# A change to a kernel

A Trainium2 kernel in raw Bass. Each change is traced through the code before it is run; then its result is given, and at the end why.

## The inputs

From the reference program:

~~~python
D_MODEL = 1024
BATCH = 1
SEQ = 256
DEPTH = 2
CTX_LEN = 256
GRID_W = 64
N_MIXERS = 2
N_HEADS = 8
HEAD_DIM = 64
V_DIM = 2 * HEAD_DIM
QK_WIDTH = N_HEADS * 2 * HEAD_DIM
V_WIDTH = N_HEADS * V_DIM
ROPE_THETA = 10000.0
ROPE_PAIRS = HEAD_DIM // 4
N_FOURIER_GROUPS = 4
FOURIER_GROUP = D_MODEL // N_FOURIER_GROUPS
D_FF = 2816
N_MOD = 9
Q_BLOCK = 128
EPS = 1e-6
N_ATTN_LAYERS = (DEPTH + N_MIXERS - 1) // N_MIXERS
N_FOURIER_LAYERS = DEPTH // N_MIXERS
DEPTH_2 = 1
CHUNK = 64
SB_BLOCK = 128
SB_HEADS = 8
SB_HEAD_DIM = 64
SB_WIDTH = SB_HEADS * SB_HEAD_DIM
RET_HEADS = 8
RET_QK_DIM = 64
RET_V_DIM = 128
RET_QK_WIDTH = RET_HEADS * RET_QK_DIM
RET_V_WIDTH = RET_HEADS * RET_V_DIM
IN_COLS = 3 * SB_WIDTH + 2 * RET_QK_WIDTH + 2 * RET_V_WIDTH
N_BRANCHES = 2
ROPE_BASE = 10000.0
N_GROUPS = 4
EXPERTS_PER_GROUP = 4
N_EXPERTS = N_GROUPS * EXPERTS_PER_GROUP
TOP_K_IN_GROUP = 2
D_FF_EXPERT = 512
_drawn_inputs = setup_inputs
def setup_inputs(seed=0):
    out = dict(first_inputs(seed))
    for name, value in second_inputs(seed + 1).items():
        if name != "x":
            out[name + "_2"] = value
    return out
def setup_inputs(seed=0):
    import zlib
    import numpy as np
    out = dict(_drawn_inputs(seed))
    spreads = {}
    factors = {'attn_q_g': 3.68,
     'attn_k_g': 4.026,
     'attn_lam_q1': 3.816,
     'attn_lam_k1': 5.071,
     'attn_lam_q2': 3.929,
     'attn_lam_k2': 8.0,
     'norm_mix_g_2': 2.679,
     'b_gate_2': 6.304,
     'ret_norm_g_2': 5.062,
     'norm_ffn_g_2': 3.184,
     'b_group_router_2': 4.149,
     'b_expert_router_2': 4.061,
     'norm_final_g_2': 2.841}
    for name, (base, spread) in spreads.items():
        noise = np.random.default_rng([zlib.crc32(name.encode()), seed]).standard_normal(out[name].shape)
        drawn = base * np.exp(spread * noise) if base else spread * noise
        out[name] = __import__('jax').numpy.asarray(drawn.astype(out[name].dtype))
    for name, factor in factors.items():
        out[name] = (out[name] * factor).astype(out[name].dtype)
    return out
~~~

## The kernel

This version passes the check below. Parts that the changes do not touch are left out, as marked.

~~~python
from contextlib import ExitStack
import numpy as np
import concourse.bass as bass
from concourse import mybir
F32 = mybir.dt.float32
F32R = mybir.dt.float32r
ALU = mybir.AluOpType
ACT = mybir.ActivationFunctionType
AX_X = mybir.AxisListType.X
P = 128
D = 1024
KD = D // P
# ... lines 13 to 26 left out
MOD_FIRST = 3 * D // MOD_W
# ... lines 28 to 137 left out
        at, n = CONST[name]
# ... lines 139 to 154 left out
    before = (i[:, None] < i[None, :]).astype(np.float32)
# ... lines 156 to 214 left out
def stream():
    def ffn(name):
        for t, size in enumerate(THIRDS):
# ... lines 218 to 238 left out
    yield "wout", 2, KD
def build(nc, t, out):
    ph = phases()
# ... lines 242 to 245 left out
    with ExitStack() as ctx:
# ... lines 247 to 317 left out
        x_rstd = [sb(f"x_rstd{i}", 4 * BOTH, at=at) for i, at in enumerate((region, region + 4 * KD * BOTH))]
# ... lines 319 to 351 left out
        A.at = modw_at
# ... lines 353 to 406 left out
        landed = [sem(f"landed{u}") for u in range(U)]
# ... lines 408 to 415 left out
        slot_landed = [sem(f"slot_landed{m}") for m in range(MOD_FIRST)]
# ... lines 417 to 434 left out
        in_x = slot_landed[MOD_NEED:MOD_FIRST]
# ... lines 436 to 446 left out
        moe_hi = sem("moe_hi")
        moe_lo = sem("moe_lo")
        moe_used = sem("moe_used")
# ... lines 450 to 469 left out
        def ring(hi_, i):
            j = i % RING
            if j < U:
                return (hi if hi_ else lo)[:, j * SLOT:(j + 1) * SLOT]
            at = (j - U + (0 if hi_ else 2)) * SLOT
            return ring_lo[:, at:at + SLOT]
        def raw_slab(i):
            j = i % RAWS
            return (raw if j < U else raw_more)[:, j % U * SLOT:(j % U + 1) * SLOT]
# ... lines 479 to 485 left out
            first = up_at(t + 1) + (PAIR_UP if t + 1 < PAIRS else 0)
            return first + 2 * c + 1 - b if t == MIXED else first + (0 if b else DOWN_SLABS) + c
        def small(t, b):
            return b == 1 and t < IN_GROUP
        def rank_of(t, b):
            return ((0, 3), (1, 2))[t // IN_GROUP][b]
        def turn_of(t, b):
            if t >= IN_GROUP:
                return (t - MIXED + ONE_BLOCK) % IN_GROUP
            return (t - QUARTERED + ONE_BLOCK) % IN_GROUP if b else t
        def blocks_in(t, b):
            if t == ONE_BLOCK and b == 0:
                return (0,)
            if t == MIXED:
                return () if b else (MIX,)
            if t == QUARTERED and b:
                return (QUART,)
            return (((0, 1), (SMALL,)), ((2,), (3,)))[t // IN_GROUP][b]
        def blocks_before(t):
            return 3 * min(t, IN_GROUP) + 2 * max(t - IN_GROUP, 0) - (1 if t > ONE_BLOCK else 0) - (1 if t > MIXED else 0)
        def lows_before(t):
            return 2 * t - (1 if t > ONE_BLOCK else 0) - (2 if t > MIXED else 0)
        def silu_order(t):
            return blocks_in(t, 0) + blocks_in(t, 1)
        def turned_with(t, b):
            return blocks_in(t, b)[::-1]
        def turn_order(t):
            return turned_with(t, 0) + turned_with(t, 1)
        WHOLE = [up_index(t, c, 1) for t in range(IN_GROUP) for c in range(UP_SLABS)] + [down_index(t, c, 1) for t in range(IN_GROUP) for c in range(DOWN_SLABS)]
        WHOLE += [up_index(MIXED, c, b) for c in range(UP_SLABS) for b in range(2)] + [down_index(MIXED, c, b) for c in range(DOWN_SLABS) for b in range(2)]
# ... lines 516 to 522 stand in the diff
        UP_BANK = {0: 2, 1: 0, 2: 2, 3: 3, SMALL: 3, MIX: 2, QUART: 3}
        Y_BANK = {0: 4, 1: 6, 2: 4, 3: 6, SMALL: 1}
        Y_ORDER = (0, 1, 3, 2)
        def side(b):
            return 0 if b == MIX else b % 2
        def mix_rows(b):
            return slice(0, HALF) if b else slice(HALF, P)
        def chunk_of(q):
            return q // 2 + 2 * (q % 2)
        def gate_of(b):
            if b == QUART:
                return bank(3, P)
            return bank(3, SEQ) if b == SMALL else bank(GATE_BANK[b])
        def up_of(b):
            if b == QUART:
                return bank(3, P, SEQ)
            return bank(3, SEQ, SEQ) if b == SMALL else bank(UP_BANK[b])
        def turned_of(b):
            if b == QUART:
                return bank(3, P)
            return bank(3, SEQ) if b == SMALL else bank(UP_BANK[b])
        def sg_of(b):
            if b == QUART:
                return sg_small[:, 0:P]
            return sg_small[:, :] if b == SMALL else sg[:, side(b) * 512:(side(b) + 1) * 512]
        def hf_of(b):
            if b == QUART:
                return hf_small[:, 0:P]
            return hf_small[:, :] if b == SMALL else hf[:, side(b) * 512:(side(b) + 1) * 512]
        def mh_of(n, t, b):
# ... lines 553 to 582 left out
        def row_unit(m):
            if m < MOD_FIRST:
                return 0, m, mod_early[m], slot_landed[m], 16 if m < MOD_NEED else 32
            j = m - MOD_FIRST
            dst = mod_gap[j] if j < 4 else modw[:, (j - 4) * KD * MOD_W:(j - 3) * KD * MOD_W]
            return 1, MOD_UNITS - MOD_LATE + j, dst, slot_landed[j], 32
# ... lines 589 to 669 left out
        S = {}
# ... lines 671 to 674 left out
        for name in ("lo_ahead", "in_lam", "v_done", "qk_summed", "in_dft", "in_dec0", "in_dec1", "ro_scaled", "in_router", "router_scaled",
# ... lines 676 to 685 left out
                     "g_ps", "g_hi", "g_lo", "m_silu", "m_hidden", "m_turned", "mh_hi_done", "mh_lo_done",
# ... lines 687 to 708 left out
        def _(sp):
            def mod_unit(l, m, dst, landed_):
                sp.dma_start(dst.rearrange("p (k n) -> p k n", k=KD), k128(t["w_mod"][l])[:, :, bass.ds(m * MOD_W, MOD_W)]).then_inc(landed_, 16)
            def slab(r, u, nk, src, first=False):
                if not first:
                    sp.wait_ge(lo_ready, U * (r - 1) + u + 1)
                sp.dma_start(raw[:, u * SLOT:u * SLOT + nk * P].rearrange("p (k n) -> p k n", k=nk), src).then_inc(landed[u], 16)
# ... lines 716 to 719 left out
            def first_unit(m):
                mod_unit(0, UNIT_ORDER[m], mod_early[m][:, :], slot_landed[m])
            for i, src in enumerate((t["ctx"], t["x"])):
# ... lines 723 to 778 left out
            def ffn(name, w_gu, w_d, mods=False, ahead=None):
                at = 0
                for th, size in enumerate(THIRDS):
# ... lines 782 to 830 left out
            for i, name in enumerate(("attn_lam_q1", "attn_lam_k1", "attn_lam_q2", "attn_lam_k2")):
# ... lines 832 to 835 left out
            def waves(th):
                if th == 1:
                    sp.wait_ge(evacuated, 4 * ph["l0f2.up0"][0])
                    sp.dma_start(dft[:, :], t["dft"]).then_inc(S["in_dft"], 16)
# ... lines 840 to 843 left out
            for dst, src in ((hhi, edge_hi), (hlo, edge_lo)):
                sp.dma_start(edge_rows(dst).bitcast(F32), src[:, :].bitcast(F32)).then_inc(S["in_dft"], 16)
# ... lines 846 to 858 left out
                return after
            sp.wait_ge(evacuated, 4 * ph["sbq"][0])
            decay_load(0)
            decay_load(1)
            sp.dma_start(wr[:, :].rearrange("p (k n) -> p k n", k=KD)[:, :, 0:4], k128(t["w_group_router_2"][0])).then_inc(S["in_router"], 16)
            sp.dma_start(wr[:, :].rearrange("p (k n) -> p k n", k=KD)[:, :, 4:20], k128(t["w_expert_router_2"][0])).then_inc(S["in_router"], 16)
            sp.dma_start(rbias[:, 0:4], t["b_group_router_2"][0:1, :].to_broadcast([P, 4])).then_inc(S["in_router"], 16)
            sp.dma_start(rbias[:, 4:20], t["b_expert_router_2"][0:1, :].to_broadcast([P, 16])).then_inc(S["in_router"], 16)
            plain("gates", t["w_gate_2"][0], 0, after=decays("gates"))
            plain("sbout", t["w_sb_out_2"][0], 0, 4, after=decays("sbout"))
            plain("rg", w, 28, after=decays("rg"))
            plain("retout", t["w_ret_out_2"][0], 0)
            plain("wout", t["w_out_2"][0], 0)
            sp.wait_ge(S["mix_lo"], KD)
            sp.dma_start(slot_rows[:, :], t["slot_rows"]).then_inc(S["in_router"], 16)
            sp.dma_start(gfin[:, :], t["norm_final_g_2"].rearrange("(a n) -> a n", a=1).to_broadcast([P, D])).then_inc(S["in_router"], 16)
            sp.wait_ge(slab_done, U * (ph["wout"][0] + 2))
            experts = {}
            def expert_at(t_, b, ready):
                p = IN_GROUP * rank_of(t_, b) + turn_of(t_, b)
                sp.wait_ge(S["rt_order"], ready)
                experts[t_, b] = sp.value_load(order[0:1, p:p + 1], min_val=0, max_val=N_GROUPS * IN_GROUP - 1)
            def expert_rows(w, t_, b):
                return w[0].rearrange("e (k p) n -> p e k n", p=P)[:, bass.ds(experts[t_, b], 1)]
            def moe_slab(i, src):
                if i - RAWS in split_no:
                    sp.wait_ge(moe_lo, parts_through(i - RAWS))
                elif i >= RAWS:
                    sp.wait_ge(moe_used, i - RAWS + 1)
# ... lines 888 to 896 stand in the diff
                moe_slab(down_index(t_, c, b), expert_rows(t["w_exp_down_2"], t_, b)[:, :, c].rearrange("p a n -> p (a n)"))
            for t_ in range(PAIRS):
                if t_ == MIXED:
                    for b in range(2):
                        expert_at(t_, b, 2)
                    for c in range(UP_SLABS):
                        for b in range(2):
                            up_load(t_, c, b)
                for half in range(0 if t_ == MIXED else 2):
                    for b in range(2):
                        if half == 0:
                            expert_at(t_, b, 2 if t_ or b else 1)
                        for c in range(4 * half, 4 * half + 4):
                            up_load(t_, c, b)
                if t_ - 1 == MIXED:
                    for c in range(DOWN_SLABS):
                        for b in (1, 0):
                            down_load(t_ - 1, c, b)
                elif t_:
                    for b in (1, 0):
                        for c in range(DOWN_SLABS):
                            down_load(t_ - 1, c, b)
            for b in (1, 0):
                for c in range(DOWN_SLABS):
                    down_load(PAIRS - 1, c, b)
            sp.wait_ge(S["fin_out"], 1)
            sp.dma_start(out[0, 0:P, :], out_t[:, 0:D]).then_inc(out_done, 16)
            sp.wait_ge(out_done, 32)
        @block.scalar
        def _(act):
# ... lines 927 to 931 left out
            def split_hi(r, u, nk, wait_done=True):
                act.wait_ge(landed[u], 16 * r + 16)
                if wait_done:
                    act.wait_ge(slab_done, U * (r - 1) + u + 1)
                nc.scalar.activation(hi[:, u * SLOT:u * SLOT + nk * P], raw[:, u * SLOT:u * SLOT + nk * P], ACT.Copy).then_inc(hi_ready, 1)
# ... lines 937 to 964 left out
            def mod_scale(r, u, lowest):
# ... lines 966 to 968 left out
                for k in range(MOD_SCALED):
                    at = (u * KD + k) * MOD_W
                    ins = nc.scalar.activation(modw[:, at:at + MOD_W], modw[:, at:at + MOD_W], ACT.Copy, scale=csil[:, k:k + 1])
                ins.then_inc(mod_scaled, 1)
            def row_copy(batch):
# ... lines 974 to 979 left out
                nc.scalar.activation(row_buffer(batch), bank(BATCH_BANK[batch], MOD_W), ACT.Copy).then_inc(mod_rows_copied, 1)
            def hidden_pair(r, p, T, j, split0, split1, part=None):
# ... lines 982 to 985 left out
                nc.scalar.activation(chunk(hhi, j, part=part or tok(T)), hf[:, p * BOTH:p * BOTH + T], ACT.Copy).then_inc(hhi_ready, 1)
                split1()
            def late_hi(late, k):
                s, gain, set_ = late
                if s == FOURIER_NORM:
                    nc.scalar.activation(xf[:, k * SEQ:(k + 1) * SEQ], chunk(xs, k, part=X_COLS), ACT.Copy, scale=gain(k)).then_inc(S["xf_ready"], 1)
                    return
                if k == 0 and set_ is not None:
                    nc.scalar.activation(shift_column(0), shift_of(*set_), ACT.Copy)
                nc.scalar.activation(chunk(nhi, k, part=X_COLS), chunk(xs, k, part=X_COLS), ACT.Copy, scale=gain(k)).then_inc(nhi_ready, 1)
            def hidden_pair_late(r, p, h, j, split0, split1):
# ... lines 997 to 1000 left out
                nc.scalar.activation(chunk(hhi, j, part=H_COLS), hf[:, p * BOTH:p * BOTH + SEQ], ACT.Copy).then_inc(hhi_ready, 1)
# ... lines 1002 to 1009 left out
            def ffn(name, T, squares=None, mods=False, late=None, norm=None):
                for th, size in enumerate(THIRDS):
# ... lines 1012 to 1077 left out
            for i, junk in enumerate((sq, nt, sg, hf)):
# ... lines 1079 to 1146 left out
            def keep_v(c, half):
# ... lines 1148 to 1152 left out
                nc.scalar.activation(dst, bank(half).rearrange("p (t n) -> p t n", t=2), ACT.Copy).then_inc(evacuated, 1)
# ... lines 1154 to 1165 left out
            def turned_copy(n):
# ... lines 1167 to 1171 left out
                nc.scalar.activation(dst, bank(weight_bank(n)).rearrange("p (k n) -> p k n", k=4), ACT.Copy).then_inc(S["at_copied"], 1)
# ... lines 1173 to 1179 left out
            def o_hi(h):
                act.wait_ge(S["on_turned"], h + 1)
                nc.scalar.activation(chunk(nhi, h, part=slice(0, SEQ)), bank(TURN_BANK[h % TILES], SEQ), ACT.Copy, scale=gqk[:, 0:1]).then_inc(S["on_hi"], 1)
# ... lines 1183 to 1222 left out
            for g in range(FOURIER_GROUPS):
                act.wait_ge(S["y_done"], 2 * g + 1)
                nc.scalar.activation(spectrum(g, 0), bank(SPEC_BANK[g][0], SPEC_W), ACT.Copy, scale=rstd[:, 0:1]).then_inc(S["y_copied"], 1)
            def freq_hi(g, n):
                act.wait_ge(S["f_done"], n)
                nc.scalar.activation(frequencies(hhi, g), bank(FREQ_BANK[g], SEQ + 1), ACT.Copy).then_inc(S["f_hi"], 1)
                act.wait_ge(S["f_hi"], 2 * g + 1)
                nc.scalar.activation(chunk(hhi, FOURIER_GROUPS + g, part=H_COLS)[0:P - 1], turned_tokens(hhi, g), ACT.Copy).then_inc(S["f_hi"], 1)
# ... lines 1231 to 1233 left out
            nc.scalar.activation(edge_hi[:, :], bank(EDGE_BANK, SEQ, 0, slice(0, FOURIER_GROUPS)), ACT.Copy).then_inc(S["y_copied"], 1)
# ... lines 1235 to 1240 left out
            def rows_hi(k):
                act.wait_ge(nt_ready, scaled_before(6) + k + 1)
                nc.scalar.activation(chunk(nhi, k, part=slice(0, SEQ)), nt[:, (k % 2) * BOTH:(k % 2) * BOTH + SEQ], ACT.Copy).then_inc(nhi_ready, 1)
# ... lines 1244 to 1246 left out
            def beside(T):
                for c in range(4):
                    if T == SBO_AT[c]:
                        act.wait_ge(S["sbo_done"], c + 1)
                        nc.scalar.activation(chunk(nhi, c, part=X_COLS), bank(6, SEQ), ACT.Copy).then_inc(S["sb_hi"], 1)
# ... lines 1252 to 1284 left out
            def ret_hi(h):
                act.wait_ge(S["mix_full"], h + 1)
                nc.scalar.activation(chunk(nhi, h, part=X_COLS), yr[:, h * SEQ:(h + 1) * SEQ], ACT.Copy).then_inc(S["ro_hi"], 1)
# ... lines 1288 to 1291 left out
            def mix_hi(c):
                act.wait_ge(S["gate_raw"], c + 1)
                nc.scalar.activation(chunk(nhi, c, part=slice(0, SEQ)), gates[:, c * SEQ:(c + 1) * SEQ], ACT.Copy).then_inc(S["mix_hi"], 1)
            plain("retout", side=mix_hi)
            plain("wout")
            nc.scalar.activation(rootc[:, :], epsc[:, :], ACT.Sqrt)
            for q in range(4):
                act.wait_ge(S["xt_turned"], q + 1)
                for h in range(2):
                    nc.scalar.activation((hf, sg)[q // 2][:, (2 * q % 4 + h) * SEQ:(2 * q % 4 + h + 1) * SEQ].rearrange("p (k f) -> p k f", k=2), turned_pair(q)[:, :, h], ACT.Square,
                                         accum_out=tn("ss", 8)[:, 2 * q + h:2 * q + h + 1]).then_inc(S["xt_sq"], 1)
                nc.scalar.activation(token_pair(uhi, q), turned_pair(q), ACT.Copy).then_inc(S["xt_hi"], 1)
            act.wait_ge(var_ready, 15)
            act.wait_ge(S["xt_sq"], 8)
            for h in range(2):
                root = nc.scalar.activation(tn("inv", 2)[:, h:h + 1], tn("ss", 8)[:, 6 + h:7 + h], ACT.Sqrt, bias=tn("mean", 2)[:, h:h + 1], scale=1.0 / D)
            root.then_inc(rstd_ready, 1)
            for h in range(2):
                act.wait_ge(S["rt_max"], h + 1)
                nc.scalar.activation(tn("e", 8)[:, 4 * h:4 * h + 4], lg[:, 20 * h:20 * h + 4], ACT.Exp, bias=tn("negm", 2)[:, h:h + 1],
                                     accum_out=tn("sum", 2)[:, h:h + 1]).then_inc(S["rt_exp"], 1)
            def gather_hi(k, first):
                act.wait_ge(S["g_ps"], (0 if first else KD) + k + 1)
                at = k * XG_SLOTS + (0 if first else SLOTS_FIRST)
                if not first:
                    nc.scalar.activation(xg_small[:, k * HALF:(k + 1) * HALF], bank(4 + k % 4, HALF, SEQ), ACT.Copy, scale=col("norm_ffn", k))
                nc.scalar.activation(xghi[:, at:at + SEQ], bank(first_bank(k) if first else 4 + k % 4, SEQ), ACT.Copy, scale=col("norm_ffn", k)).then_inc(S["g_hi"], 1)
            def silu(t_, blocks, used):
                act.wait_ge(moe_used, used)
                for b in blocks:
                    if t_:
                        act.wait_ge(S["m_hidden"], blocks_before(t_))
                    else:
                        act.wait_ge(S["ws_ready"], 1)
                    if b in (MIX, QUART):
                        act.wait_ge(S["g_lo"], 2 * KD + 1)
                    nc.scalar.activation(sg_of(b), gate_of(b), ACT.Silu, scale=wslot[:, 5 * b + 4:5 * b + 5]).then_inc(S["m_silu"], 1)
            def hidden_hi(t_, blocks):
                for b in blocks:
# ... lines 1331 to 1342 stand in the diff
                q = split_no[i]
                act.wait_ge(slot_landed[i % RAWS], 16 * (i // RAWS + 3))
                if q >= RING:
                    act.wait_ge(moe_used, SPLIT[q - RING] + 1)
                nc.scalar.activation(ring(True, q), raw_slab(i), ACT.Copy).then_inc(moe_hi, 1)
            def y_hi(t_, b):
                act.wait_ge(moe_used, down_index(t_, DOWN_SLABS - 1, 0 if b in blocks_in(t_, 0) else 1) + 1)
                for n in range(2):
                    at = side(b) * D + n * 512
# ... lines 1352 to 1362 stand in the diff
            nc.scalar.activation(tn("e2", 2), tn("d", 2), ACT.Exp).then_inc(S["rt_e2"], 1)
            def moe_step(t_, m):
                if t_ == 0 and m == 10:
                    for k in range(KD):
                        gather_hi(k, False)
                    silu(0, (0, 1), up_index(0, 3, 0) + 1)
                if t_ == 0 and m == 12:
                    silu(0, (SMALL,), up_index(0, 3, 1) + 1)
                if t_ == 1 and m == 4:
                    hidden_hi(0, (1, 0))
                if t_ == 1 and m == 5:
                    hidden_hi(0, (SMALL,))
                if t_ >= 2 and m < 2:
                    hidden_hi(t_ - 1, turned_with(t_ - 1, m))
                if t_ == IN_GROUP + 1 and m == 5:
                    for b in blocks_in(0, 0):
                        y_hi(IN_GROUP - 1, b)
                if t_ == MIXED:
                    if m == 8:
                        silu(t_, (MIX,), up_index(t_, 3, 1) + 1)
                elif 0 < t_ < PAIRS and m in (10, 14):
                    b = (m - 10) // 4
                    silu(t_, blocks_in(t_, b), up_index(t_, 3, b) + 1)
            for t_ in range(PAIRS + 1):
                for m in range((PAIR_UP if t_ < PAIRS else 0) + (PAIR_DOWN if t_ else 0)):
                    if t_ == 0 and m < 4:
                        continue
                    moe_step(t_, m)
                    moe_split_hi(up_at(t_) + m)
            nc.scalar.activation(rootc[:, :], epsc[:, :], ACT.Sqrt)
            y_hi(PAIRS - 1, 3)
            for n in range(2):
                act.wait_ge(moe_used, down_index(PAIRS - 1, DOWN_SLABS - 1, 0) + n)
                nc.scalar.activation(uhi[:, n * 512:(n + 1) * 512], bank(Y_BANK[2] + n), ACT.Copy).then_inc(S["yo_hi"], 1)
# ... lines 1397 to 1405 left out
            nc.scalar.activation(out_t[:, D:2 * D], out_t[:, D:2 * D], ACT.Copy, scale=tn("rstd", 2)[:, 1:2]).then_inc(rstd_ready, 1)
# ... lines 1407 to 1409 left out
        def _(dve):
# ... lines 1411 to 1416 left out
            def split_lo(r, u, nk):
                dve.wait_ge(hi_ready, U * r + u + 1)
                s = slice(u * SLOT, u * SLOT + nk * P)
                v.tensor_tensor(lo[:, s], raw[:, s], hi[:, s].bitcast(F32), ALU.subtract).then_inc(lo_ready, 1)
# ... lines 1421 to 1454 left out
            def late_lo(late, k):
                s, gain, set_ = late
                dve.wait_ge(nhi_ready, splits_before(s) + k + 1)
                if k == 0 and set_ is not None:
                    v.tensor_tensor(shift_column(1), shift_of(*set_), shift_column(0).bitcast(F32), ALU.subtract)
                v.scalar_tensor_tensor(out=chunk(nlo, k, part=X_COLS), in0=chunk(xs, k, part=X_COLS), scalar=gain(k),
                                       in1=chunk(nhi, k, part=X_COLS).bitcast(F32), op0=ALU.mult, op1=ALU.subtract).then_inc(nlo_ready, 1)
# ... lines 1462 to 1517 left out
            def hidden_pair(r, p, T, h, j, split0, split1, part=None):
# ... lines 1519 to 1526 left out
                v.tensor_tensor(chunk(hlo, j, part=part or tok(T)), f, chunk(hhi, j, part=part or tok(T)).bitcast(F32), ALU.subtract).then_inc(hlo_ready, 1)
# ... lines 1528 to 1537 left out
            def hidden_pair_late(r, p, h, late_h, j, split0, split1, scaled, gated):
# ... lines 1539 to 1555 left out
                v.tensor_tensor(chunk(hlo, j, part=H_COLS), f, chunk(hhi, j, part=H_COLS).bitcast(F32), ALU.subtract).then_inc(hlo_ready, 1)
# ... lines 1557 to 1559 left out
            def ffn(name, T, gate, squares, mods=False, late=None, norm=None):
                for th, size in enumerate(THIRDS):
# ... lines 1562 to 1614 left out
            def add_to_x(T, gate):
                def evac(u, c):
                    g = gate(c)
                    for i, (col_, at) in enumerate(zip(g, (T - SEQ, 0))):
# ... lines 1619 to 1629 left out
            def norm_apply(s, T, gain, shift, root):
                def lo_of(k):
                    dve.wait_ge(nhi_ready, splits_before(s) + k + 1)
                    for b, at in zip(shift(k), (T - SEQ, 0)):
                        part = slice(BOTH - T + at, BOTH - T + at + SEQ)
                        f = nt[:, (k % 2) * BOTH + at:(k % 2) * BOTH + at + SEQ]
                        ins = v.scalar_tensor_tensor(out=chunk(wide_lo, k, part=part), in0=f, scalar=b,
                                                     in1=chunk(wide_hi, k, part=part).bitcast(F32), op0=ALU.add, op1=ALU.subtract)
# ... lines 1638 to 1659 left out
            def take_mod(sets, l, b0, b1, last=True):
                for i, (k, cond) in enumerate(sets):
# ... lines 1662 to 1667 left out
            def gain_cols(sets, l, s, signal=None):
                for i, (k, _) in enumerate(sets):
# ... lines 1670 to 1727 left out
            def first_lo(k):
                dve.wait_ge(nhi_ready, k + 1)
                dve.wait_ge(nt_ready, k + 1)
                v.tensor_tensor(chunk(wide_lo, k, part=slice(0, BOTH)), nt[:, (k % 2) * BOTH:(k % 2 + 1) * BOTH],
                                chunk(wide_hi, k, part=slice(0, BOTH)).bitcast(F32), ALU.subtract).then_inc(nlo_ready, 1)
            def first_slab_lo(u, part, signal=None):
                dve.wait_ge(hi_ready, u + 1)
                at = slice(u * SLOT + part.start, u * SLOT + part.stop)
                ins = v.tensor_tensor(lo[:, at], raw[:, at], hi[:, at].bitcast(F32), ALU.subtract)
# ... lines 1737 to 1791 left out
            for i, name in enumerate(("q_g", "k_g")):
# ... lines 1793 to 1842 left out
            link(v.tensor_tensor(lams[:, 4:5], lams[:, 3:4], lams[:, 2:3], ALU.subtract))
# ... lines 1844 to 1873 left out
            def o_lo(h):
                dve.wait_ge(S["on_hi"], h + 1)
                v.scalar_tensor_tensor(out=chunk(nlo, h, part=slice(0, SEQ)), in0=bank(TURN_BANK[h % TILES], SEQ), scalar=gqk[:, 0:1],
                                       in1=chunk(nhi, h, part=slice(0, SEQ)).bitcast(F32), op0=ALU.mult, op1=ALU.subtract).then_inc(S["on_lo"], 1)
# ... lines 1878 to 1930 left out
            def freq_lo(g):
                dve.wait_ge(S["f_hi"], 2 * g + 1)
                v.tensor_tensor(frequencies(hlo, g), bank(FREQ_BANK[g], SEQ + 1), frequencies(hhi, g).bitcast(F32), ALU.subtract).then_inc(S["f_lo"], 1)
# ... lines 1934 to 1938 left out
            v.tensor_tensor(edge_lo[:, :], bank(EDGE_BANK, SEQ, 0, slice(0, FOURIER_GROUPS)), edge_hi[:, :].bitcast(F32), ALU.subtract).then_inc(S["y_copied"], 1)
# ... lines 1940 to 1948 left out
            def rows_lo(k):
                dve.wait_ge(nhi_ready, splits_before(7) + k + 1)
                v.tensor_tensor(chunk(nlo, k, part=slice(0, SEQ)), nt[:, (k % 2) * BOTH:(k % 2) * BOTH + SEQ],
                                chunk(nhi, k, part=slice(0, SEQ)).bitcast(F32), ALU.subtract).then_inc(nlo_ready, 1)
# ... lines 1953 to 1976 left out
            def beside(T):
                for c in range(4):
                    if T == SBO_LO_AT[c]:
                        dve.wait_ge(S["sb_hi"], c + 1)
                        v.tensor_tensor(chunk(nlo, c, part=X_COLS), bank(6, SEQ), chunk(nhi, c, part=X_COLS).bitcast(F32), ALU.subtract).then_inc(S["sb_lo"], 1)
                for c in range(4):
                    if T == SOFT_AT[c]:
# ... lines 1984 to 1987 left out
                        link(v.tensor_tensor(wk(2), wk(2), wk(3), ALU.subtract))
                    if T == SUM_AT[c]:
                        dve.wait_ge(S["suf_done"], c + 1)
                        v.tensor_tensor(wk3(1), wk3(2), two(6), ALU.subtract).then_inc(S["arg_done"], 1)
# ... lines 1992 to 1994 left out
                if T in ROT_AT:
                    j = ROT_AT.index(T)
                    for i, x in enumerate((rq, rk)):
# ... lines 1998 to 2038 left out
            def ret_lo(h):
                dve.wait_ge(S["ro_hi"], h + 1)
                v.tensor_tensor(chunk(nlo, h, part=X_COLS), yr[:, h * SEQ:(h + 1) * SEQ], chunk(nhi, h, part=X_COLS).bitcast(F32), ALU.subtract).then_inc(S["ro_lo"], 1)
# ... lines 2042 to 2061 left out
            def mix_lo(c):
                dve.wait_ge(S["mix_hi"], c + 1)
                v.tensor_tensor(chunk(nlo, c, part=slice(0, SEQ)), gates[:, c * SEQ:(c + 1) * SEQ], chunk(nhi, c, part=slice(0, SEQ)).bitcast(F32),
                                ALU.subtract).then_inc(S["mix_lo"], 1)
# ... lines 2066 to 2077 left out
            def pair_lo(q):
                dve.wait_ge(S["xt_hi"], q + 1)
                v.tensor_copy(token_pair(x_tok, q), turned_pair(q))
                v.tensor_tensor(token_pair(ulo, q), turned_pair(q), token_pair(uhi, q).bitcast(F32), ALU.subtract).then_inc(S["xt_lo"], 1)
# ... lines 2082 to 2090 left out
            plain("wout", add_to_x(SEQ, lambda c: [1.0]), side=pair_rows)
# ... lines 2092 to 2172 left out
            v.tensor_tensor(masks[:, :, 1], group, masks[:, :, 0], ALU.subtract)
# ... lines 2174 to 2179 left out
            link(v.tensor_tensor(spots[:, :, 1], others, spots[:, :, 0], ALU.subtract))
# ... lines 2181 to 2185 left out
                                    ALU.is_equal).then_inc(S["rt_place"], 1)
            wide_ranks = sg[:, 0:192].rearrange("p (n k) -> p n k", k=16)
            def wide_rank(r):
                return wide_ranks[:, 4 * r:4 * r + 4]
            place_tokens(0, SLOTS_FIRST)
            ranked, of_rank = sg_small[:, 160:172].rearrange("p (r g) -> p r g", r=3), sg_small[:, 172:220].rearrange("p (r g j) -> p r g j", r=3, g=4)
            link(v.tensor_tensor(ranked, above.unsqueeze(1).to_broadcast([P, 3, 4]), slot_row("four")[:, 1:4].unsqueeze(2).to_broadcast([P, 3, 4]), ALU.is_equal))
            link(v.tensor_tensor(of_rank, ranked.unsqueeze(3).to_broadcast([P, 3, 4, 4]), fewest4.unsqueeze(1).to_broadcast([P, 3, 4, 4]), ALU.mult))
            for r in range(3):
                ins = v.tensor_tensor(wide_rank(r), of_rank[:, r].rearrange("p g j -> p (g j)").unsqueeze(1).to_broadcast([P, 4, 16]), experts, ALU.mult)
            link(ins)
            link(v.reduce_sum(sg_small[:, 220:232], wide_ranks, AX_X))
            v.tensor_copy(order[:, 4:16], sg_small[:, 220:232]).then_inc(S["rt_order"], 1)
            def gather_lo(k, first):
                dve.wait_ge(S["g_hi"], (0 if first else KD) + k + 1)
                at = k * XG_SLOTS + (0 if first else SLOTS_FIRST)
                at = slice(at, at + SEQ)
                v.scalar_tensor_tensor(out=xglo[:, at], in0=bank(first_bank(k) if first else 4 + k % 4, SEQ), scalar=col("norm_ffn", k), in1=xghi[:, at].bitcast(F32),
                                       op0=ALU.mult, op1=ALU.subtract).then_inc(S["g_lo"], 1)
            def moe_split_lo(i):
                if i not in split_no:
                    return
                q = split_no[i]
                dve.wait_ge(moe_hi, parts_through(i))
                v.tensor_tensor(ring(False, q), raw_slab(i), ring(True, q).bitcast(F32), ALU.subtract).then_inc(moe_lo, 1)
            for i in range(4):
                for j in range(2):
                    gather_lo(2 * i + j, True)
                    if i == 0:
# ... lines 2215 to 2223 stand in the diff
            def by_group(x):
                return x.rearrange("p h (g j) -> p h j g", g=4)
            spread, placed = (sg_small[:, at:at + 32].rearrange("p (h j g) -> p h j g", h=2, j=4) for at in (64, 96))
            turned_by = sg_small[:, 0:32].rearrange("p (h j g) -> p h j g", h=2, j=4)
            chosen_rank, shifted = tn2("chosen_rank", 4), tn2("shifted", 4)
            one_two = sg_small[:, 160:192].rearrange("p (m h n) -> p m h n", m=2, h=2)
            first_choice, second_choice = one_two[:, 0], one_two[:, 1]
            in_group = group.unsqueeze(2).to_broadcast([P, 2, 4, 4])
            v.tensor_tensor(spread, by_group(l3[:, :, 4:20]), in_group, ALU.mult)
            v.tensor_tensor(placed, by_group(better.rearrange("p (h n) -> p h n", h=2)[:, :, 4:20]), in_group, ALU.mult)
            for h in range(2):
                ins = v.tensor_tensor(turned_by[:, h], group[:, h].unsqueeze(1).to_broadcast([P, 4, 4]), fewest.rearrange("p (g j) -> p j g", g=4), ALU.mult)
            link(ins)
            v.reduce_sum(tn2("in", 4), spread, AX_X)
            v.reduce_sum(shifted, turned_by, AX_X)
            link(v.reduce_sum(chosen_rank, placed, AX_X))
            v.reduce_max(tn("v1", 2), tn2("in", 4), AX_X)
            for n in range(2):
                v.tensor_scalar(first_choice[:, :, 4 * n:4 * n + 4], chosen_rank, 0.5, None, ALU.is_lt)
                ins = v.tensor_scalar(second_choice[:, :, 4 * n:4 * n + 4], chosen_rank, 1.0, None, ALU.is_equal)
            link(ins)
            link(v.tensor_tensor(tn2("in", 4), tn2("in", 4), second_choice[:, :, 0:4], ALU.mult))
            link(v.reduce_sum(tn("v2", 2), tn2("in", 4), AX_X))
            v.tensor_tensor(tn("d", 2), tn("v2", 2), tn("v1", 2), ALU.subtract).then_inc(S["rt_e2"], 1)
            turns = sg_small[:, 192:256].rearrange("p (m h j t) -> p m h j t", m=2, h=2, j=4)
            for j in range(IN_GROUP):
                at = (j - ONE_BLOCK) % IN_GROUP
                for m in range(2):
                    ins = v.tensor_tensor(turns[:, m, :, j], one_two[:, m, :, at:at + 4], shifted[:, :, j:j + 1].to_broadcast([P, 2, 4]), ALU.mult)
# ... lines 2253 to 2269 left out
            def mix_operands():
                dve.wait_ge(S["ws_ready"], 1)
                dve.wait_ge(S["g_hi"], 2 * KD)
                dve.wait_ge(S["g_lo"], 2 * KD)
# ... lines 2274 to 2281 left out
                v.tensor_tensor(xg_mix[:, :].rearrange("p (k n) -> p k n", k=KD), high, low, ALU.add).then_inc(S["g_lo"], 1)
            def hidden(t_, blocks, used):
                dve.wait_ge(moe_used, used)
                for b in blocks:
                    if b in (MIX, QUART):
                        dve.wait_ge(S["g_lo"], 2 * KD + 1)
# ... lines 2288 to 2292 left out
            def hidden_lo(t_, blocks):
                for b in blocks:
# ... lines 2295 to 2297 left out
                    v.tensor_tensor(mh_of(1, t_, b), turned_of(b), mh_of(0, t_, b).bitcast(F32), ALU.subtract).then_inc(S["mh_lo_done"], 1)
            def y_lo(b):
                for n in range(2):
                    at = side(b) * D + n * 512
                    dve.wait_ge(S["yo_hi"], y_sent(b, n))
                    v.tensor_tensor(ulo[:, at:at + 512], bank(Y_BANK[b] + n), uhi[:, at:at + 512].bitcast(F32), ALU.subtract).then_inc(S["yo_lo"], 1)
            def small_add(t_):
                dve.wait_ge(moe_used, down_index(t_, DOWN_SLABS - 1, 1) + 1)
# ... lines 2306 to 2314 left out
            def moe_step(t_, m):
# ... lines 2316 to 2330 left out
                if t_ == IN_GROUP + 1 and m == 5:
                    for b in blocks_in(0, 0):
# ... lines 2333 to 2370 left out
        def _(pe):
# ... lines 2372 to 2383 left out
            def slab(r, u, nk, T, xh, xl, part, first=False, wide_chunk=None):
# ... lines 2385 to 2387 left out
                for j, k in enumerate([*range(k0, nk), *range(k0)]):
# ... lines 2389 to 2508 left out
            def ffn(name, T, norm, mods=False, squares=None):
# ... lines 2510 to 2512 left out
                for th, size in enumerate(THIRDS):
# ... lines 2514 to 2863 left out
            pe.wait_ge(S["in_dft"], 16)
# ... lines 2865 to 2876 left out
            def f_chunk(k):
                if k == FOURIER_GROUPS:
                    pe.wait_ge(S["in_dft"], 48)
# ... lines 2880 to 2890 left out
            def beside(T):
# ... lines 2892 to 2922 left out
                if T in ROT_AT:
# ... lines 2924 to 2928 left out
                    for i, x in enumerate((rq, rk)):
# ... lines 2930 to 2979 left out
            def chunk_rows(k):
                if k == 0:
                    pe.wait_ge(S["router_scaled"], 1)
                pe.wait_ge(evacuated, U * ph["wout"][0] + k + 1)
# ... lines 2984 to 2995 left out
            plain("wout", part=slice(0, SEQ), chunk_ready=lambda k: pe.wait_ge(S["mix_lo"], k + 1),
# ... lines 2997 to 3010 left out
            def gather(k, first):
# ... lines 3012 to 3015 left out
                if not first:
                    pe.wait_ge(S["g_lo"], max(KD + k - 3, KD))
                elif k >= 4:
                    pe.wait_ge(S["g_lo"], k - 3)
                for j, u in enumerate((uhi, ulo)):
# ... lines 3021 to 3024 left out
            def turn_places():
                pe.wait_ge(S["rt_place"], 4)
                pe.wait_ge(S["g_lo"], KD - 1)
                for b in range(5):
                    for h in range(2):
                        ins = pe.transpose(ps[:, 4 * 512 + b * SEQ + h * P:4 * 512 + b * SEQ + (h + 1) * P], pmat[:, h * SLOTS + b * P:h * SLOTS + (b + 1) * P].bitcast(F32), const("ident"))
                ins.then_inc(S["sm_ps"], 1)
            def slab_split(i):
                q = split_no[i]
                if i:
                    pe.wait_ge(moe_lo, parts_through(i))
                return ring(True, q), ring(False, q)
            def slab_whole(i):
                pe.wait_ge(slot_landed[i % RAWS], 16 * (i // RAWS + 3))
                return raw_slab(i)
            def up_slab(t_, c, b_):
                i = up_index(t_, c, b_)
                h_, l_ = (ring(hl, split_no[i]) for hl in (True, False))
                def operands(b, j):
                    o = gate_of(b) if c < 4 else up_of(b)
                    k = 2 * (c % 4) + j
                    xh, xl = (x[:, k * XG_SLOTS + b * P:k * XG_SLOTS + (b + 1) * P] for x in (xghi, xglo))
                    return o, xh, xl, slice(j * 512, (j + 1) * 512), k == 0, k == KD - 1
                def high_pair(b, j):
                    o, xh, xl, w, first, _ = operands(b, j)
                    pe.matmul(o, xh, h_[:, w], start=first, stop=False)
                    pe.matmul(o, xl, h_[:, w], start=False, stop=False)
                def low_product(b, j):
                    o, xh, _, w, _, last = operands(b, j)
                    return pe.matmul(o, xh, l_[:, w], start=False, stop=last)
                def chunk_pair(b, j):
                    o, xh, xl, w, first, last = operands(b, j)
# ... lines 3057 to 3085 stand in the diff
                    if c == 4 and b == 1:
                        pe.wait_ge(S["m_silu"], blocks_before(t_) + silu_order(t_).index(0) + 1)
                    for j in range(2):
                        ins = chunk_pair(b, j)
                ins.then_inc(moe_used, 1)
            def up_small(t_, c):
                i = up_index(t_, c, 1)
                w = slab_whole(i)
                if c == 4:
                    pe.wait_ge(S["m_silu"], blocks_before(t_) + silu_order(t_).index(SMALL) + 1)
                o = gate_of(SMALL) if c < 4 else up_of(SMALL)
                for j in range(2):
                    k = 2 * (c % 4) + j
                    for q in range(2):
                        at = j * 512 + q * SEQ
                        ins = pe.matmul(o[q * HALF:(q + 1) * HALF], xg_small[:, k * HALF:(k + 1) * HALF], w[:, at:at + SEQ], start=(k == 0), stop=(k == KD - 1))
                ins.then_inc(moe_used, 1)
            def down_slab(t_, c, b_):
                i = down_index(t_, c, b_)
                h_, l_ = slab_split(i)
                e = t_ % IN_GROUP
                for b in blocks_in(t_, b_):
                    xh, xl = (mh_of(n, t_, b)[:, c * P:(c + 1) * P] for n in range(2))
                    for n in range(2):
                        o, w = bank(Y_BANK[b] + n), slice(n * 512, (n + 1) * 512)
                        pe.matmul(o, xh, h_[:, w], start=(e == c == 0), stop=False)
                        pe.matmul(o, xh, l_[:, w], start=False, stop=False)
                        ins = pe.matmul(o, xl, h_[:, w], start=False, stop=(e == c == 3))
                ins.then_inc(moe_used, 1)
            def down_small(t_, c):
                i = down_index(t_, c, 1)
                w = slab_whole(i)
                if t_ == QUARTERED:
                    pe.wait_ge(S["g_lo"], 2 * KD + 1)
# ... lines 3120 to 3123 left out
                ins.then_inc(moe_used, 1)
            def up_mix(c):
                i = up_index(MIXED, c, 0)
                w = [slab_whole(i + b) for b in range(2)]
                if c == 0:
                    pe.wait_ge(S["g_lo"], 2 * KD + 1)
                o = gate_of(MIX) if c < 4 else up_of(MIX)
                for j in range(2):
                    k = 2 * (c % 4) + j
                    for b in range(2):
                        ins = pe.matmul(o[mix_rows(b)], xg_mix[:, k * P + b * HALF:k * P + (b + 1) * HALF], w[b][:, j * 512:(j + 1) * 512],
                                        start=(k == 0), stop=(k == KD - 1))
                        if j:
                            ins.then_inc(moe_used, 1)
            def down_mix(c):
                i = down_index(MIXED, c, 1)
                w = [slab_whole(i + 1 - b) for b in range(2)]
                for n in range(2):
                    for b in (1, 0):
# ... lines 3143 to 3145 left out
                        if n:
                            ins.then_inc(moe_used, 1)
            def up_quarter(c):
# ... lines 3149 to 3158 left out
                ins.then_inc(moe_used, 1)
# ... lines 3160 to 3199 left out
            for c in range(4):
                if c:
                    pe.wait_ge(S["g_lo"], 2 * c + 2)
# ... lines 3203 to 3214 left out
            for c in range(4):
                pe.wait_ge(S["g_lo"], KD + 2 * c + 2)
# ... lines 3217 to 3262 left out
            for n in range(2):
# ... lines 3264 to 3270 left out
                ins.then_inc(moe_used, DOWN_SLABS - 1 if n == 0 else 1)
# ... lines 3272 to 3300 left out
~~~

## The check

Each version is built for the chip and then run in the instruction-level simulator with its race detector on. The run must end, and the outputs must be finite and agree with the reference within bounds. A version can fail by a data race, a semaphore race, a deadlock, NaN or inf, wrong values, a read of memory that it has not written, or a refusal by the build. The simulator fills memory that was never written with NaN and refuses most reads of bytes that still belong to an earlier tile. The race detector takes semaphore waits and drains, with what follows from them, as order. Queue order serves between TensorE's matmuls and transposes, except in the row-tile case below; on another engine it does not order a compute instruction's write after an earlier compute instruction's read, whatever the distance. It also counts as data races, when nothing orders them, two engines on one PSUM bank and 32-partition quadrant, reads included; two matmuls from different row tiles of one tiling mode into one bank and quadrant; and two Pool instructions in which different Q7 cores both read or both write the same 16 partitions, the cores being counted from each operand's start partition. A wait on an engine's compute instruction covers its earlier compute instructions. Most reads of SBUF or PSUM bytes last written under another tensor's name are refused, padding included.

## Change 1, to the kernel above

~~~diff
--- before.py
+++ after.py
@@ -516,7 +516,7 @@
         SPLIT = [i for i in range(N_EXPERTS * (UP_SLABS + DOWN_SLABS)) if i not in WHOLE]
         split_no = {i: q for q, i in enumerate(SPLIT)}
         def parts_through(i):
-            return split_no[i] + 2
+            return split_no[i] + (3 if i else 2)
         def first_bank(k):
             return (6, 7, 2, 3)[k % 4]
         GATE_BANK = {0: 0, 1: 1, 2: 0, 3: 1, SMALL: 3, MIX: 0, QUART: 3}
@@ -888,9 +888,9 @@
                 sp.dma_start(raw_slab(i), src).then_inc(slot_landed[i % RAWS], 16)
             def up_load(t_, c, b):
                 w = expert_rows(t["w_exp_gate_2"] if c < 4 else t["w_exp_up_2"], t_, b)
-                if t_ == c == b == 0:
-                    for j, half_landed in enumerate((slot_landed[0], S["in_dft"])):
-                        sp.dma_start(raw_slab(0)[:, j * 512:(j + 1) * 512], w[:, :, j:j + 1].rearrange("p a k n -> p (a k n)")).then_inc(half_landed, 16)
+                if t_ == b == 0 and c < 2:
+                    for j, half_landed in enumerate((slot_landed[c], S["in_dft"])):
+                        sp.dma_start(raw_slab(c)[:, j * 512:(j + 1) * 512], w[:, :, 2 * c + j:2 * c + j + 1].rearrange("p a k n -> p (a k n)")).then_inc(half_landed, 16)
                     return
                 moe_slab(up_index(t_, c, b), w[:, :, 2 * (c % 4):2 * (c % 4) + 2].rearrange("p a k n -> p (a k) n"))
             def down_load(t_, c, b):
@@ -1331,12 +1331,12 @@
                     act.wait_ge(S["m_turned"], blocks_before(t_) + turn_order(t_).index(b) + 1)
                     turned = turned_of(b).rearrange("p (q n) -> p q n", q=4) if b == QUART else turned_of(b)
                     nc.scalar.activation(mh_of(0, t_, b), turned, ACT.Copy).then_inc(S["mh_hi_done"], 1)
-            def first_slab_hi(j):
-                act.wait_ge(slot_landed[0], 48)
+            def half_slab_hi(i, j):
+                act.wait_ge(slot_landed[i], 48)
                 if j:
-                    act.wait_ge(S["in_dft"], 64)
+                    act.wait_ge(S["in_dft"], 64 + 16 * i)
                 at = slice(j * 512, (j + 1) * 512)
-                nc.scalar.activation(ring(True, 0)[:, at], raw_slab(0)[:, at], ACT.Copy).then_inc(moe_hi, 1)
+                nc.scalar.activation(ring(True, i)[:, at], raw_slab(i)[:, at], ACT.Copy).then_inc(moe_hi, 1)
             def moe_split_hi(i):
                 if i not in split_no:
                     return
@@ -1352,11 +1352,15 @@
                     nc.scalar.activation(uhi[:, at:at + 512], bank(Y_BANK[b] + n), ACT.Copy).then_inc(S["yo_hi"], 1)
             for j in range(2):
                 gather_hi(j, True)
-                first_slab_hi(j)
+                half_slab_hi(0, j)
             for i in range(1, 4):
                 gather_hi(2 * i, True)
                 gather_hi(2 * i + 1, True)
-                moe_split_hi(i)
+                if i == 1:
+                    for j in range(2):
+                        half_slab_hi(1, j)
+                else:
+                    moe_split_hi(i)
             act.wait_ge(S["sm_ps"], 1)
             nc.scalar.activation(smat[:, :], ps[:, 4 * 512:4 * 512 + 5 * SEQ], ACT.Copy).then_inc(S["sm_done"], 1)
             act.wait_ge(S["rt_e2"], 1)
@@ -2215,9 +2219,13 @@
                         dve.wait_ge(moe_hi, j + 1)
                         at = slice(j * 512, (j + 1) * 512)
                         v.tensor_tensor(ring(False, 0)[:, at], raw_slab(0)[:, at], ring(True, 0)[:, at].bitcast(F32), ALU.subtract).then_inc(moe_lo, 1)
-                if i:
+                if i > 1:
                     moe_split_lo(i)
                 if i == 1:
+                    for j in range(2):
+                        dve.wait_ge(moe_hi, 3 + j)
+                        at = slice(j * 512, (j + 1) * 512)
+                        v.tensor_tensor(ring(False, 1)[:, at], raw_slab(1)[:, at], ring(True, 1)[:, at].bitcast(F32), ALU.subtract).then_inc(moe_lo, 1)
                     pair_lo(3)
                 if i == 2:
                     place_tokens(SLOTS_FIRST, SLOTS)
@@ -3057,29 +3065,18 @@
                     pe.matmul(o, xh, h_[:, w], start=first, stop=False)
                     pe.matmul(o, xh, l_[:, w], start=False, stop=False)
                     return pe.matmul(o, xl, h_[:, w], start=False, stop=last)
-                if i == 0:
+                if i < 2:
                     for j in range(2):
-                        pe.wait_ge(moe_hi, j + 1)
-                        pe.wait_ge(S["g_lo"], j + 1)
+                        pe.wait_ge(moe_hi, 2 * i + j + 1)
+                        pe.wait_ge(S["g_lo"], 2 * i + j + 1)
                         for b in blocks_in(t_, b_):
                             high_pair(b, j)
-                        pe.wait_ge(moe_lo, j + 1)
+                        pe.wait_ge(moe_lo, 2 * i + j + 1)
                         for b in blocks_in(t_, b_):
                             ins = low_product(b, j)
                     ins.then_inc(moe_used, 1)
                     return
-                if i == 1:
-                    pe.wait_ge(moe_hi, parts_through(i))
-                    for b in blocks_in(t_, b_):
-                        for j in range(2):
-                            high_pair(b, j)
                 pe.wait_ge(moe_lo, parts_through(i))
-                if i == 1:
-                    for b in blocks_in(t_, b_):
-                        for j in range(2):
-                            ins = low_product(b, j)
-                    ins.then_inc(moe_used, 1)
-                    return
                 for b in blocks_in(t_, b_):
                     if 2 <= t_ < IN_GROUP + 2 and c == 0 and GATE_BANK[b] == Y_BANK[SMALL]:
                         pe.wait_ge(S["ys_added"], t_ - 1)
~~~

### Trace

1. The hunks.
   - `parts_through`: the offset becomes 3 for every slab but 0, so it touches thresholds on `moe_hi` and `moe_lo`.
   - `up_load`: slab 1 (t_=0, c=1, b=0) is now loaded as two 512-column DMAs. They signal `slot_landed[1]` and `S["in_dft"]`.
   - `half_slab_hi(i, j)`: ACT waits `slot_landed[i]` at 48 and `S["in_dft"]` at `64 + 16 * i`, and copies into `ring(True, i)`.
   - The ACT loop splits slab 1 in halves after `gather_hi(2)` and `gather_hi(3)`.
   - The DVE loop writes `ring(False, 1)` in halves, with waits on `moe_hi` of 3 and 4.
   - PE `up_slab`: slabs 0 and 1 share a half-by-half path, and the old special case for `i == 1` goes.

2. Part counts. Slab 0 gives 2 parts, slab 1 now gives 2, and every later split slab gives 1. The totals through slabs 0, 1 and 2 are 2, 4 and 5.
   - `split_no[i] + (3 if i else 2)` gives 0+2=2, 1+3=4 and 2+3=5.
   - A later slab with q=20 gives 23, which is 4 parts plus slabs 2 to 20 (19 parts).
   - SP's wait `moe_lo, parts_through(i - RAWS)` for the reload of slot 0 uses 2, and for slot 1 uses 4. Both mean the whole slab has been read by DVE. Since DVE waited for ACT's matching part, ACT's read is covered too. The counts agree.

3. Addresses and shapes. `w` is `expert_rows(...)`, with dims p, e, k, n.
   - For c=1 the slice is `2 * c + j:2 * c + j + 1`, so k is 2 and then 3.
   - The old slab took `2 * (c % 4):2 * (c % 4) + 2`, the same two chunks. Each flattens to 512 columns, into `[:, 0:512]` and `[:, 512:1024]`.
   - `raw_slab(c)` is slab index c, and `up_index(0, 1, 0)` is served by position 1, as the removed `if i == 1` branch assumed. All 1024 columns are written before a complete read.

4. ACT and DVE progress. Could the halves lock?
   - ACT does `gather_hi` 2 and 3, then half 0 and half 1, so `moe_hi` becomes 3 and 4.
   - DVE at i=1 does `gather_lo` 2 and 3, each waiting on `g_hi` 3 and 4, then waits `moe_hi` 3 and 4. Nothing in ACT's halves waits on DVE.
   - Next, DVE's `moe_split_lo(2)` waits `moe_hi` for 5, and ACT's `moe_split_hi(2)` supplies it. No cycle forms.
   - The two DVE pieces use disjoint halves of `ring(False, 1)`.

5. PE, for c=1.
   - j=0 waits `moe_hi` 3, `g_lo` 3 and `moe_lo` 3. j=1 waits for 4 of each.
   - The surrounding `pe.wait_ge(S["g_lo"], 2 * c + 2)` already asks for 4, so the inner `g_lo` waits add nothing.
   - `high_pair` reads the `ring(True, 1)` half, guarded by `moe_hi`. `low_product` reads the `ring(False, 1)` half, guarded by `moe_lo`.
   - `operands` gives k=2 and 3, so `first` and `last` are false and sums continue in banks 0 and 1 for blocks 0 and 1. For k=0 the start flag was set once per bank.
   - `ins` increments `moe_used` once, as before. Removing the old branch loses only waits that the half waits replace.

6. `slot_landed[1]`. The old whole-slab wait was `16 * (1 // RAWS + 3)` = 48. One DMA of 16 still raises it, and the half wait asks for 48. The next increment there belongs to slab 1+RAWS, whose issue waits for `moe_lo` 4. No other increment can stand in for it.

7. `S["in_dft"]`. Printed increments are the `t["dft"]` load (16) and two edge loads (32 together), giving 48. PE's `wait_ge(S["in_dft"], 48)` takes these well before the expert phase. The slab halves then add 16 each, giving 64 and 80. Lines 840 to 858 are partly left out, but the 64 of the passing code agrees with a base of 48.

8. Can the wait for 64 be met only by slab 0's second half? SP for t_=0, half=0, b=0 runs `expert_at(0, 0, 1)`, then `for c in range(4): up_load(t_, c, b)`.
   - c=0 issues two DMAs, the second on `in_dft`, and returns.
   - c=1 at once issues two more, the second on `in_dft`. Neither call has a `wait_ge`.
   - So DMA A (`raw_slab(0)[:, 512:1024]`) and DMA B (`raw_slab(1)[:, 512:1024]`) are in flight on one semaphore at value 48.

9. The 16 of each of these two DMAs is made up of separate increments from the engines it runs on. The Trainium skill's DMA page says that with two DMAs in flight on one semaphore, a wait for the first one's total can pass on early increments of the second, with the first not fully landed. It also says completion is not FIFO per issuing engine. For example, 10 increments from A and 6 from B give 64 while six engines' shares of A are missing.

10. Who relies on it? `half_slab_hi(0, 1)` waits `S["in_dft"], 64 + 16 * 0` and then reads `raw_slab(0)[:, 512:1024]`. Its other wait, `slot_landed[0]` at 48, covers only the first half's DMA, and A carries nothing on it. Could an earlier ACT wait hold B back? B's issue depends on no ACT step after A; SP simply proceeds. Nothing closes this. Before the change A was the sole increment after 48, so 64 was unambiguous.

11. The wait for 80 in `half_slab_hi(1, 1)` is the sum of everything issued, so it is exact. DVE's `moe_hi` waits inherit the fault of step 10: its read of `raw_slab(0)`'s second half is ordered after A only through ACT's wait at 64.

12. Weighing. Counts, addresses, banks and progress all hold. The fault is the wait for 64 on `in_dft`, which increments from two unordered DMAs can meet. A data race on `raw_slab(0)`'s second half would follow from it, but the ambiguous wait is the cause and comes first. Values may well be right in a simulated order, yet the detector should object to the semaphore. The forecast is a semaphore race.

Verdict before the run: it fails with a semaphore race (chance of passing: 6 in 100).

### Result

The version failed with a semaphore race.

~~~text
SemaphoreRace: Activation (I-4999) waits for semaphore $163 in_dft >= 64, which can be met by SP (I-1479) (incremented it to 64) and also by SP (I-1489) (incremented it to 80): on hardware the wait may pass after either.
~~~

## Trying a fix

Steps 8 to 10 found it: SP (I-1479), slab 0's second half, raises in_dft to 64, and SP (I-1489), slab 1's, to 80; both are in flight at Activation (I-4999)'s wait for 64. The second must be issued after the first has landed.

~~~diff
--- before.py
+++ after.py
@@ -891,4 +891,6 @@
                 if t_ == b == 0 and c < 2:
                     for j, half_landed in enumerate((slot_landed[c], S["in_dft"])):
+                        if c and j:
+                            sp.wait_ge(S["in_dft"], 64)
                         sp.dma_start(raw_slab(c)[:, j * 512:(j + 1) * 512], w[:, :, 2 * c + j:2 * c + j + 1].rearrange("p a k n -> p (a k n)")).then_inc(half_landed, 16)
                     return
~~~

Before slab 1's second half is issued, only slab 0's can bring in_dft from 48 to 64. Its later increment to 80 is therefore ordered after the increments that Activation's wait for 64 counts. SP waits only for its own issued DMA, so no cycle forms, and no count or semaphore is added. The remaining risk is a part count or bank order in lines left out that the first fault hid. Chance of passing: 91 in 100.

The patched version passed the check.

The run confirms that `sp.wait_ge(S["in_dft"], 64)` before slab 1's second half removes the race, with the part counts intact; the patched version was not run on a chip. The patch cures the fault and keeps both slabs halved. It gives up the overlap of the two second halves, and SP issues slabs 2 and 3 only after that wait too. The try says that the second DMA must be issued after the first has landed, which is stricter than needed: a separate semaphore for slab 1's second half would keep that overlap.

## Why change 1 failed

A wait for at least a count is safe from an uncounted increment when that increment is ordered after the wait, or after the increments that the wait counted. In the earlier kernel only c=0 was halved, so no increment followed 64.

A chip is exposed too: the Trainium skill's DMA page says that two in-flight DMAs on one semaphore can pass the first one's wait early, with stale reads seen in one trn2 test program.

The trace in hindsight. The forecast was right, for the right cause. Step 8 decided it, finding both DMAs issued with no wait between them; step 9 supplied the rule and step 10 the reader that relies on 64.

Step 7 rested on partly omitted lines for the base of 48; the message's 64 and 80 settle it. The data race named as a consequence in step 12 comes from the same fault, and the patched version lacks it. That counts, banks and progress hold, as steps 2 to 6 say, fits the pass of the patched version, which keeps those lines.

To carry over. When a change makes a second DMA signal a semaphore that already serves a first, check whether anything holds the second DMA back until the first one's increments have all arrived or the wait for their total has passed.
